# A change to a kernel

A Trainium2 kernel in raw Bass. Each change is traced through the code before it is run; then its result is given, and at the end why.

## The inputs

From the reference program:

~~~python
D_MODEL = 1024
BATCH = 1
SEQ = 256
DEPTH = 2
N_META = 16
NORM_EPS = 1e-6
RWKV_HEADS = 8
RWKV_HEAD_DIM = 64
RWKV_WIDTH = RWKV_HEADS * RWKV_HEAD_DIM
LORA_W = 64
LORA_A = 64
LORA_G = 128
RWKV_IN = 3 * RWKV_WIDTH + LORA_W + LORA_A + LORA_G
GN_EPS = 64e-5
LRU_BLOCKS = 8
LRU_BLOCK = 64
LRU_WIDTH = LRU_BLOCKS * LRU_BLOCK
CONV_WIDTH = 4
LRU_C = 8.0
EVEN_IN = RWKV_IN + 2 * LRU_WIDTH
EVEN_MIX = RWKV_WIDTH + LRU_WIDTH
GLA_HEADS = 4
GLA_DK = 128
GLA_DV = 256
GLA_KEY_WIDTH = GLA_HEADS * GLA_DK
GLA_VAL_WIDTH = GLA_HEADS * GLA_DV
GLA_LORA = 16
GLA_TAU = 16.0
GLA_CHUNK = 64
ODD_IN = 2 * GLA_KEY_WIDTH + 2 * GLA_VAL_WIDTH + GLA_LORA
N_GROUPS = 4
EXPERTS_PER_GROUP = 8
N_EXPERTS = N_GROUPS * EXPERTS_PER_GROUP
TOP_K = 2
EXPERT_FF = 256
N_EVEN = (DEPTH + 1) // 2
N_ODD = DEPTH // 2
kernel_name = 'hybrid_rwkv7_rglru_gla_hmoe'
~~~

The reference program's inputs, by name, type and shape:

~~~text
x: float32 [1, 256, 1024]
meta: float32 [16, 1024]
e_norm: float32 [1, 1024]
e_w_in: float32 [1, 1024, 2816]
e_mu: float32 [1, 1792]
e_decay0: float32 [1, 512]
e_decay_up: float32 [1, 64, 512]
e_iclr0: float32 [1, 512]
e_iclr_up: float32 [1, 64, 512]
e_gate_up: float32 [1, 128, 512]
e_k_k: float32 [1, 512]
e_k_a: float32 [1, 512]
e_r_k: float32 [1, 512]
e_ln_g: float32 [1, 512]
e_ln_b: float32 [1, 512]
e_conv_w: float32 [1, 4, 512]
e_conv_b: float32 [1, 512]
e_lru_wa: float32 [1, 8, 64, 64]
e_lru_ba: float32 [1, 512]
e_lru_wx: float32 [1, 8, 64, 64]
e_lru_bx: float32 [1, 512]
e_lru_lambda: float32 [1, 512]
e_w_out: float32 [1, 1024, 1024]
o_norm: float32 [1, 1024]
o_w_in: float32 [1, 1024, 3088]
o_g_up: float32 [1, 16, 512]
o_g_b: float32 [1, 512]
o_head_gain: float32 [1, 1024]
o_w_out: float32 [1, 1024, 1024]
m_norm: float32 [2, 1024]
m_w_group: float32 [2, 1024, 4]
m_b_group: float32 [2, 4]
m_w_router: float32 [2, 1024, 32]
m_b_router: float32 [2, 32]
m_w_gate: float32 [2, 32, 1024, 256]
m_w_up: float32 [2, 32, 1024, 256]
m_w_down: float32 [2, 32, 256, 1024]
final_norm: float32 [1024]
~~~

## The kernel

This version passes the check below. Parts that the changes do not touch are left out, as marked.

~~~python
from contextlib import ExitStack
import concourse.bass as bass
from concourse import mybir
ALU = mybir.AluOpType
ACT = mybir.ActivationFunctionType
AXX = mybir.AxisListType.X
F32 = mybir.dt.float32
BF16 = mybir.dt.bfloat16
I32 = mybir.dt.int32
U32 = mybir.dt.uint32
P = 128
D = 1024
KD = D // P
META = 16
SEQ = 256
T = META + SEQ
L = 64
NC = 5
TP = NC * L
PAD = TP - T
# ... lines 21 to 23 left out
O_IN = 3088
NE = 32
# ... lines 26 to 31 stand in the diff
TILES = [(META, P), (META + P, P), (0, META)]
PV = {}
# ... lines 34 to 38 left out
    _at += _rows
NPV = _at
# ... lines 41 to 47 stand in the diff
            return ctx.enter_context(nc.sbuf_tensor(name, shape, dt))
        def sem(name):
            return ctx.enter_context(nc.semaphore(name))
        ps = ctx.enter_context(nc.psum_tensor("ps", [P, 8, 512], F32))
        RA = sb("RA", [P, 12288])
        W = sb("W", [P, 21 * SLAB])
        U = sb("U", [P, 8192])
        hT = sb("hT", [P, KD, T])
        ident = sb("ident", [P, P])
# ... lines 57 to 59 left out
        before = sb("before", [P, P])
# ... lines 61 to 67 left out
        slam = sb("slam", [P, 8, 4])
        omka = sb("omka", [P, 4])
        epsb = sb("epsb", [P, 2])
# ... lines 71 to 78 stand in the diff
                n *= d
            v = W[:, first * SLAB:first * SLAB + n]
# ... lines 81 to 85 left out
        def s(name):
            if name not in S:
                S[name] = sem(name)
            return S[name]
# ... lines 90 to 98 left out
        X, XT, YY = (arr(i, NC, 4, L) for i in (3, 4, 5))
# ... lines 100 to 123 left out
        PT = arr(14, 3, 4, L)
# ... lines 125 to 129 left out
        sqG = arr(10, 8, T)
        elast = sb("elast", [P, 4, NC])
# ... lines 132 to 154 stand in the diff
        rsM = rt(T)
        LG = rt(3, NG + NE)
        BI = rt(NG + NE)
        gmax, gsum, v1, v2, w1, w2 = (rt(3) for _ in range(6))
        eg, ohg, sg4 = rt(3, NG), rt(3, NG), rt(3, NG)
# ... lines 160 to 177 stand in the diff
        @block.sync
        def _(sp):
            sp_passes = {-1: 0}
            for n, (t0, cnt) in enumerate(TILES):
                src = a["x"][0, t0 - META:t0 - META + cnt, :] if t0 else a["meta"]
                sp.dma_start(xtok[0:cnt, n, :], src).then_inc(s("ld_x"), 16)
            w_in = a["e_w_in"][0].rearrange("(p k) c -> p k c", k=KD)
            for g in range(11):
                if g >= 6:
                    sp.wait_ge(s("proj_done"), 2 * (g - 5))
                c0 = E_TILES[2 * g] * P
                sp.dma_start(wring[:, g % 6], w_in[:, :, c0:c0 + 2 * P]).then_inc(s(f"ld_w{g % 6}"), 16)
            sp.wait_ge(s("h_ready"), 5)
            sp.dma_start(wout, a["e_w_out"][0].rearrange("(k p) d -> p k d", p=P)).then_inc(s("ld_wout"), 16)
            def experts(y):
# ... lines 193 to 215 stand in the diff
            sp.wait_ge(s("pe_end"), 1)
            w_o = a["o_w_in"][0].rearrange("(p k) c -> p k c", k=KD)
            for g, (c0, w) in enumerate(O_GROUPS):
                if g >= 6:
                    sp.wait_ge(s("o_grp"), g - 5)
# ... lines 221 to 227 stand in the diff
            for n in range(2):
                sp.wait_ge(s("out_set"), n + 1)
                sp.dma_start(out[0, n * P:(n + 1) * P, :], yrow[:, n, 0, :]).then_inc(s("st_out"), 16)
            sp.wait_ge(s("st_out"), 32)
        @block.scalar
        def _(act):
            act_passes = {-1: 0}
            n_link = [0]
            def link(ins):
                n_link[0] += 1
                ins.then_inc(s("act_chain"), 1)
                act.wait_ge(s("act_chain"), n_link[0])
# ... lines 240 to 265 left out
            def evac(n):
                m = E_TILES[n]
                act.wait_ge(s("proj_done"), n + 1)
                src = ps[:, n % 4, 0:T]
                if 14 <= m < 18:
                    dst = xb[:, m - 14, 3:T + 3]
                elif m >= 18:
                    dst = gb[:, m - 18]
                else:
# ... lines 275 to 279 left out
                    dst = raw[:, i % 4, 1:T + 1]
# ... lines 281 to 339 left out
            for n in range(5 * NC):
                act.wait_ge(s("y_done"), n + 1)
                nc.scalar.activation(YY[:, n % NC], ps[:, 4 + n % 2, 0:256].rearrange("p (j v) -> p j v", j=4),
                                     ACT.Copy).then_inc(s("y_evac"), 1)
            for c in range(NC):
# ... lines 345 to 351 left out
                nc.scalar.activation(oT[:, :, c * L:(c + 1) * L], ps[:, 2, 0:256].rearrange("p (j v) -> p j v", j=4),
                                     ACT.Copy).then_inc(s("o_evac"), 1)
# ... lines 354 to 366 left out
            def experts(y):
                p0 = act_passes[y - 1]
# ... lines 369 to 371 left out
                act.dma_start(BI[:, 0:NG], a["m_b_group"][y:y + 1, :].broadcast_to([P, NG])).then_inc(s("ld_bi"), 16)
                act.dma_start(BI[:, NG:], a["m_b_router"][y:y + 1, :].broadcast_to([P, NE])).then_inc(s("ld_bi"), 16)
# ... lines 374 to 413 stand in the diff
            act.dma_start(gupO[:, :], a["o_g_up"][0]).then_inc(s("ld_gupO"), 16)
            norm(2, xnO, rsO, ("h_ready", 10))
            for n in range(29):
                act.wait_ge(s("oproj"), n + 1)
                b = ps[:, n % 4]
                if n == 0:
                    args = (gdT, b[0:16, 0:T], ACT.Copy)
                elif n < 5:
                    args = (qO[:, n - 1, PAD:TP], b[:, 0:T], ACT.Copy)
                elif n < 9:
                    args = (kO[:, n - 5, PAD:TP], b[:, 0:T], ACT.Copy)
                elif n < 21:
                    g, t = (n - 9) // 3, (n - 9) % 3
                    rows = 64 if t == 2 else P
                    args = (Vo[0:rows, t, g * 256:(g + 1) * 256], b[0:rows, 0:256], ACT.Copy)
                else:
                    args = (rr[:, n - 21], b[:, 0:T], ACT.Silu)
# ... lines 431 to 476 left out
        def _(pool):
            pool_passes = {-1: 0}
            n_link = [0]
            def link(ins):
                n_link[0] += 1
                ins.then_inc(s("pool_chain"), 1)
                pool.wait_ge(s("pool_chain"), n_link[0])
            def keep(dst, src, pattern, base, mult=1, op=ALU.is_ge):
                link(pool.affine_select(out=dst, in_=src, pattern=pattern, compare_op=op, fill=0.0, base=base,
                                        channel_multiplier=mult))
# ... lines 487 to 489 left out
            pool.sem_inc(s("consts"), 1)
# ... lines 491 to 500 left out
            for h in range(2):
                r = slice(64 * h, 64 * h + 64)
                for lev in range(6):
                    m = 1 << lev
                    nb = L // (2 * m)
                    dst = m_lev[r, lev, :].rearrange("p (b x r) -> p b x r", x=2, r=m)[:, :, 1, :]
                    one = ones[r, 0:nb * m].rearrange("p (b r) -> p b r", r=m)
                    keep(dst, one, [[-2 * m, nb], [0, m]], 0)
# ... lines 509 to 546 stand in the diff
        @block.tensor
        def _(pe):
# ... lines 549 to 559 left out
            pe.transpose(ps[:, 5, 0:NPV], pvr[0:NPV, :], ident[0:NPV, 0:NPV]).then_inc(s("pv_tr"), 1)
# ... lines 561 to 687 left out
            def out_proj(y):
                pe.wait_ge(s("ld_wout"), 16 * (y + 1))
                pe.wait_ge(s("mix_ready"), y + 1)
                for m in range(KD):
                    if m >= 4:
                        pe.wait_ge(s("res_add"), KD * y + m - 3)
# ... lines 694 to 701 left out
            def experts(y):
                p0 = pe_passes[y - 1]
# ... lines 704 to 722 left out
                for n, t in enumerate(terms):
                    for i, (lhs, rhs) in enumerate(t):
                        ins = pe.matmul(ps[:, 7, n * NE:(n + 1) * NE], lhs, rhs, start=(i == 0), stop=(i == len(t) - 1))
# ... lines 726 to 784 stand in the diff
                        pe.wait_ge(s("y_sum"), n + 1)
# ... lines 786 to 791 left out
                else:
                    pe.wait_ge(s("y_sum"), 4)
                    for n, (t0, cnt) in enumerate(TILES[:2]):
                        for k in range(KD):
# ... lines 796 to 801 stand in the diff
                return
# ... lines 803 to 806 left out
            for g, (c0, w) in enumerate(O_GROUPS):
# ... lines 808 to 817 left out
                for j, (rows, n, lhs, rhs) in enumerate(todo):
# ... lines 819 to 824 left out
                    if j == len(todo) - 1:
                        pe.wait_ge(s("oproj"), unit)
                        pe.sem_inc(s("o_grp"), 1)
# ... lines 828 to 883 left out
        def _(v):
            v_passes = {-1: 0}
            n_link = [0]
            def link(ins):
                n_link[0] += 1
                ins.then_inc(s("dve_chain"), 1)
                v.wait_ge(s("dve_chain"), n_link[0])
# ... lines 891 to 1039 left out
            for n in range(5 * NC):
# ... lines 1041 to 1047 left out
                tt(XT[:, c], XT[:, c], z[:, 1], ALU.subtract).then_inc(s("z_used"), 1)
                if lev < 5:
                    v.wait_ge(s("z_used"), n + 1)
                    v.sem_inc(s("x_set"), 1)
            v.wait_ge(s("pm_done"), NC)
            v.memset(ST, 0.0).then_inc(s("st_set"), 1)
            for c in range(NC):
# ... lines 1055 to 1058 left out
                tt(ST, STn, dlast[:, :, c:c + 1].to_broadcast([P, 4, L]), ALU.mult).then_inc(s("st_set"), 1)
# ... lines 1060 to 1066 left out
            for j in range(4):
                v.wait_ge(s("aux_evac"), 34 + j)
                link(v.reciprocal(root[:, j, 0:T], root[:, j, 0:T]))
                link(tt(oT[:, j, PAD:TP], oT[:, j, PAD:TP], root[:, j, 0:T], ALU.mult))
                link(v.tensor_scalar(oT[:, j, PAD:TP], oT[:, j, PAD:TP], col("ln_g", j), col("ln_b", j), ALU.mult, ALU.add))
# ... lines 1072 to 1083 stand in the diff
                for k in range(KD):
                    stt(out=dst[:, k], in0=hT[:, k], scalar=gains[:, gain, k:k + 1], in1=scratch,
                        op0=ALU.mult, op1=ALU.mult).then_inc(s("xn"), 1)
            def wide3(x, n):
# ... lines 1088 to 1101 stand in the diff
                for n, (_, cnt) in enumerate(TILES):
                    ins = tt(LG[0:cnt, n], ps[0:cnt, 6, n * 36:n * 36 + 36], BI[0:cnt], ALU.add)
                link(ins)
                link(v.tensor_reduce(gmax, LG[:, :, 0:NG], AXX, ALU.max))
                tt(eg, LG[:, :, 0:NG], wide3(gmax, NG), ALU.subtract).then_inc(s("route_in"), 1)
# ... lines 1107 to 1114 left out
                tt(w2, v2, v1, ALU.subtract).then_inc(s("route_in"), 1)
# ... lines 1116 to 1123 left out
                for o, oh in ((O1, oh1), (O2, oh2)):
                    for g in range(NG):
                        ins = tt(o[:, :, 8 * g:8 * g + 8], oh, ohg[:, :, g:g + 1].to_broadcast([P, 3, 8]), ALU.mult)
                link(ins)
                tt(AA, O1, O2, ALU.add).then_inc(s("A_set"), 1)
# ... lines 1129 to 1195 stand in the diff
                        continue
                    v.wait_ge(s(f"ld_y{n}"), 32 * (y + 1))
# ... lines 1198 to 1201 left out
            for i in range(5):
                v.wait_ge(s("h_tr"), i + 6)
                if i < 4:
                    t0 = TILES[i // 2][0]
                    k0 = 4 * (i % 2)
                    dst, src = hT[:, k0:k0 + 4, t0:t0 + P], ps[:, i, :].rearrange("p (k t) -> p k t", k=4)
                else:
                    dst, src = hT[:, :, 0:META], ps[:, 4, 0:P].rearrange("p (k t) -> p k t", k=8)
                tt(dst, dst, src, ALU.add).then_inc(s("h_ready"), 1)
# ... lines 1211 to 1220 left out
            v.sem_inc(s("opads"), 1)
# ... lines 1222 to 1226 left out
            v.tensor_tensor_scan(flat(CU), reset[:, :], flat(LA), 0.0, ALU.mult, ALU.add).then_inc(s("cu_set"), 1)
# ... lines 1228 to 1247 left out
            def pt_add(i):
                v.wait_ge(s("pt_done"), i + 1)
                mask = id64[:, :] if i == 0 else m_lev[:, 6 - i]
                for rows, sl, bk, n in ((slice(0, P), slice(0, 2), 2 * (i % 2), 8), (slice(0, 64), slice(2, 3), 2 * (i % 2) + 1, 4)):
                    dst = (PT if i == 0 else PTt)[rows, sl].rearrange("p s h t -> p (s h) t")
# ... lines 1253 to 1313 left out
def kernel(**inputs):
# ... lines 1315 to 1318 left out
    arrays, args = {}, {}
    for name in _INS:
        x = _np.ascontiguousarray(inputs[name])
# ... lines 1322 to 1329 stand in the diff
~~~

## The check

Each version is built for the chip and then run in the instruction-level simulator with its race detector on. The run must end, and the outputs must be finite and agree with the reference within bounds. A version can fail by a data race, a semaphore race, a deadlock, NaN or inf, wrong values, a read of memory that it has not written, or a refusal by the build. The simulator fills memory that was never written with NaN and refuses most reads of bytes that still belong to an earlier tile.

## Change 1, to the kernel above

~~~diff
--- before.py
+++ after.py
@@ -26,6 +26,7 @@
 NG = 4
 FF = 256
 NPAIR = NE // 2
+NIT = NPAIR // 2
 SLOTS = 64
 SLAB = 4 * TP
 FAR = 4096.0
@@ -41,7 +42,7 @@
 O_GROUPS = [(2048, 16), (0, 256), (256, 256), (512, 256), (768, 256)] + [(1024 + 256 * i, 256) for i in range(4)] \
     + [(2064 + 256 * i, 256) for i in range(4)]
 E_TILES = [14, 15, 16, 17, 18, 19, 20, 21, 12, 13, 4, 5, 6, 7, 0, 1, 2, 3, 8, 9, 10, 11]
-def program(nc, a, out, xn_dram, y_dram, upto=9):
+def program(nc, a, out, y_dram, upto=9):
     ctx = ExitStack()
     with ctx:
         def sb(name, shape, dt=F32):
@@ -71,8 +72,12 @@
         dlast = sb("dlast", [P, 4, NC])
         wr = sb("wr", [P, KD, NG + NE])
         np_i = sb("np_i", [P, 2], I32)
-        iota_i = sb("iota_i", [P, SLOTS], I32)
-        tok_i = sb("tok_i", [P, 3], I32)
+        iota_b = sb("iota_b", [P, SLOTS], BF16)
+        rev = sb("rev", [P, 8])
+        lims = sb("lims", [P, 5])
+        tok_i = sb("tok_i", [P, 4], I32)
+        tok_l = sb("tok_l", [P, 4], I32)
+        tokp = sb("tokp", [P, 2, 4])
         def arr(first, *dims):
             n = 1
             for d in dims:
@@ -132,23 +137,31 @@
         gupO = sb("gupO", [16, 4 * P])
         PLACE = {1: (0, 0), 2: (0, 1), 3: (1, 0), 4: (1, 1), 0: (2, 0)}
         slot_w = [RA[:, 0:12288].rearrange("p (e w) -> p e w", e=2), W[:, 0:12288].rearrange("p (e w) -> p e w", e=2)]
-        xrow = U[:, 0:3 * D].rearrange("p (t d) -> p t d", t=3)
-        yst = U[:, 0:2 * D].rearrange("p (s d) -> p s d", s=2)
-        xg = U[:, 3072:5120].rearrange("p (s d) -> p s d", s=2)
-        xgT = U[:, 5120:7168].rearrange("p (s k t) -> p s k t", s=2, k=KD)
-        sil, hid = U[:, 7168:7424], U[:, 7424:7680]
-        hidT = U[:, 7680:7936].rearrange("p (k t) -> p k t", k=2)
-        R = W[:, 12288:18432].rearrange("p (t e c) -> p t e c", t=3, e=NE)
+        xpart = U[:, 0:3072].bitcast(BF16).rearrange("p (t x d) -> p t x d", t=2, x=3)
+        xmeta = U[0:96, 3072:3584].bitcast(BF16)
+        xgT = U[:, 3584:5632].rearrange("p (k t) -> p k t", k=KD)
+        sil, hid = U[:, 5632:5888], U[:, 5888:6144]
+        hidT = U[:, 6144:6400].rearrange("p (k t) -> p k t", k=2)
+        Rb = U[:, 6400:6656].bitcast(BF16).rearrange("p (t c) -> p t c", t=2)
+        Rm = U[0:96, 6656:6784].bitcast(BF16)
+        tbs = U[:, 6784:6806].rearrange("p (b x) -> p b x", b=2)
+        sel = U[:, 6806:6814].rearrange("p (b x) -> p b x", b=2)
+        ix = U[:, 6816:6818]
+        inext, icur = (U[:, i:i + 2].bitcast(U32) for i in (6820, 6822))
+        wnext, wcur = U[:, 6824:6826], U[:, 6826:6828]
+        yst = W[:, 12288:14336].rearrange("p (s d) -> p s d", s=2)
+        rest = W[:, 14336:17408].rearrange("p (u d) -> p u d", u=6)
         yrow = W[:, 12288:18432].rearrange("p (t x d) -> p t x d", t=3, x=2)
         at = [18432]
         def rt(*dims, dt=F32):
             n = 1
             for d in dims:
                 n *= d
-            v = W[:, at[0]:at[0] + n]
-            at[0] += n
+            w = n if dt != BF16 else (n + 1) // 2
+            v = W[:, at[0]:at[0] + w]
+            at[0] += w
             if dt != F32:
-                v = v.bitcast(dt)
+                v = v.bitcast(dt)[:, 0:n]
             names = " ".join("abcd"[:len(dims)])
             return v.rearrange(f"p ({names}) -> p {names}", **{"abcd"[i]: d for i, d in enumerate(dims)}) \
                 if len(dims) > 1 else v
@@ -160,18 +173,9 @@
         pe4 = rt(3, NG, 8)
         el, oh1, oh2, s8 = (rt(3, 8) for _ in range(4))
         O1, O2, AA, WT, RM = (rt(3, NE) for _ in range(5))
-        cnt = rt(NE)
-        io = rt(SLOTS)
-        tokf = rt(3)
-        lims, cmp5 = rt(5), rt(5)
-        cmx = rt(1)
-        VV = rt(3, NPAIR, 6)
-        TB = rt(NPAIR, 6)
-        K2, WS, GI, SI = (rt(NPAIR) for _ in range(4))
-        GU, SU = rt(NPAIR, dt=U32), rt(NPAIR, dt=U32)
-        gc = [rt(1, dt=U32) for _ in range(2)]
-        sc = [rt(1, dt=U32) for _ in range(2)]
-        wc = [rt(1) for _ in range(2)]
+        RMx = rt(NE)
+        cmp5, cmx = rt(5), rt(1)
+        VV = rt(3, NPAIR, 12, dt=BF16)
         fnb = arr(0, D)
         fss = rt(2)
         assert at[0] <= 19 * SLAB
@@ -193,23 +197,27 @@
                 p0 = sp_passes[y - 1]
                 gate, up = (a[key][y].rearrange("e (p k) f -> p e (k f)", k=KD) for key in ("m_w_gate", "m_w_up"))
                 down = a["m_w_down"][y].rearrange("e (p k) d -> p e (k d)", k=2)
-                def pair(slot, i, uses):
-                    sp.wait_ge(s(f"wfree{slot}"), uses)
-                    sp.dma_start(slot_w[slot][:, :, 0:2048], gate[:, bass.ds(2 * i, 2), :]).then_inc(s(f"ld_gu{slot}"), 16)
-                    sp.dma_start(slot_w[slot][:, :, 2048:4096], up[:, bass.ds(2 * i, 2), :]).then_inc(s(f"ld_gu{slot}"), 16)
-                    sp.dma_start(slot_w[slot][:, :, 4096:6144], down[:, bass.ds(2 * i, 2), :]).then_inc(s(f"ld_d{slot}"), 16)
-                with sp.Fori(0, NPAIR // 2) as n:
+                def pair(slot, i, it):
+                    sp.wait_ge(s("gu_done"), 2 * it + slot + 1)
+                    sp.dma_start(slot_w[slot][:, :, 0:2048], gate[:, bass.ds(i, 2), :]).then_inc(s(f"ld_gu{slot}"), 16)
+                    sp.dma_start(slot_w[slot][:, :, 2048:4096], up[:, bass.ds(i, 2), :]).then_inc(s(f"ld_gu{slot}"), 16)
+                    sp.wait_ge(s("rows_done"), 2 * it + slot + 1)
+                    sp.dma_start(slot_w[slot][:, :, 4096:6144], down[:, bass.ds(i, 2), :]).then_inc(s(f"ld_d{slot}"), 16)
+                first = p0 * NIT
+                pair(0, 0, first)
+                sp.wait_ge(s("res_add"), KD * (y + 1))
+                pair(1, 2, first)
+                with sp.Fori(1, NIT) as n:
                     for slot in range(2):
-                        pair(slot, 2 * n + slot, n + p0 * (NPAIR // 2) + 1 + y)
+                        pair(slot, 4 * n + 2 * slot, n + first)
                 sp.wait_ge(s("npass"), y + 1)
                 passes = sp_passes[y] = sp.value_load(np_i[0:1, y:y + 1], min_val=1, max_val=5)
                 with sp.If(passes > 1):
                     with sp.Fori(1, passes) as q:
-                        with sp.Fori(0, NPAIR // 2) as n:
+                        with sp.Fori(0, NIT) as n:
                             for slot in range(2):
-                                pair(slot, 2 * n + slot, (q + p0) * (NPAIR // 2) + n + 1 + y)
+                                pair(slot, 4 * n + 2 * slot, (q + p0) * NIT + n)
             sp.wait_ge(s("proj_done"), 22)
-            sp.sem_inc(s("wfree0"), 1)
             experts(0)
             if upto < 2:
                 return
@@ -221,7 +229,6 @@
                 sp.dma_start(wring[:, g % 6, :, 0:w], w_o[:, :, c0:c0 + w]).then_inc(s(f"ld_w{g % 6}"), 16)
             sp.dma_start(wout, a["o_w_out"][0].rearrange("(k p) d -> p k d", p=P)).then_inc(s("ld_wout"), 16)
             sp.wait_ge(s("o_grp"), len(O_GROUPS))
-            sp.sem_inc(s("wfree0"), 1)
             experts(1)
             sp.wait_ge(s("pe_end"), 2)
             sp.dma_start(fnb, a["final_norm"].rearrange("(o d) -> o d", o=1).broadcast_to([P, D])).then_inc(s("ld_fn"), 16)
@@ -374,40 +381,60 @@
                 for n, (t0, cnt) in enumerate(TILES):
                     act.wait_ge(s("row_tr"), 3 * y + n + 1)
                     for hf in range(2):
-                        ins = nc.scalar.activation(xrow[0:cnt, n, hf * 512:(hf + 1) * 512], ps[0:cnt, 2 * n + hf, :], ACT.Copy)
-                    ins.then_inc(s("row_set"), 1)
-                    act.wait_ge(s("row_set"), 3 * y + n + 1)
-                    act.dma_start(xn_dram[t0:t0 + cnt, :], xrow[0:cnt, n, :]).then_inc(s("xn_st"), 16)
+                        src, c = ps[0:cnt, 2 * n + hf, :], slice(hf * 512, hf * 512 + 512)
+                        dst = xpart[:, n, 0, c] if n < 2 else xmeta[0:META, c]
+                        nc.scalar.activation(dst, src, ACT.Copy).then_inc(s("part1"), 1)
+                for n in range(3):
+                    for hf in range(2):
+                        act.wait_ge(s("rest1"), 6 * y + 2 * n + hf + 1)
+                        c = slice(hf * 512, hf * 512 + 512)
+                        dst = xpart[:, n, 1, c] if n < 2 else xmeta[32:32 + META, c]
+                        nc.scalar.activation(dst, rest[0:TILES[n][1], 2 * n + hf], ACT.Copy).then_inc(s("part2"), 1)
                 act.wait_ge(s("route_in"), 2 * y + 1)
                 nc.scalar.activation(eg, eg, ACT.Exp).then_inc(s("route_exp"), 1)
                 act.wait_ge(s("route_in"), 2 * y + 2)
                 nc.scalar.activation(w2, w2, ACT.Exp).then_inc(s("route_exp"), 1)
                 act.wait_ge(s("npass"), y + 1)
                 passes = act_passes[y] = act.value_load(np_i[0:1, y:y + 1], min_val=1, max_val=5)
-                act.wait_ge(s("xn_st"), 48 * (y + 1))
+                def gathered(it):
+                    act.wait_ge(s("g_done"), it + 1)
+                    for b in range(2):
+                        ins = nc.scalar.activation(xgT[:, 2 * b:2 * b + 2], ps[:, b, :].rearrange("p (k t) -> p k t", k=2),
+                                                   ACT.Copy)
+                    ins.then_inc(s("xga"), 1)
+                def tables(it):
+                    act.wait_ge(s("tb_done"), it + 1)
+                    nc.scalar.activation(tbs, ps[:, 5, 256:278].rearrange("p (b x) -> p b x", b=2), ACT.Copy) \
+                        .then_inc(s("tb_evac"), 1)
+                def step(it, more):
+                    for b in range(2):
+                        i = 2 * it + b
+                        act.wait_ge(s("gu_done"), i + 3)
+                        nc.scalar.activation(sil, ps[:, 4, 0:FF], ACT.Silu).then_inc(s("sil"), 1)
+                        if b == 1 and more:
+                            gathered(it + 1)
+                        if b == 0 and more:
+                            tables(it + 1)
+                        act.wait_ge(s("ht_done"), i + 1)
+                        nc.scalar.activation(hidT, ps[:, 5, 0:FF].rearrange("p (k t) -> p k t", k=2),
+                                             ACT.Copy).then_inc(s("hte"), 1)
+                        act.wait_ge(s("rows_done"), i + 3)
+                        act.wait_ge(s("idx_set"), i + 1)
+                        act.wait_ge(s(f"y_free{b}"), it + 1)
+                        nc.scalar.activation(yst[:, b, 0:512], ps[:, 6, :], ACT.Copy, scale=wcur[:, b:b + 1]) \
+                            .then_inc(s("ya"), 1)
                 with act.Fori(0, passes) as q:
-                    with act.Fori(0, NPAIR // 2) as n:
-                        for b in range(2):
-                            use = (q + p0) * (NPAIR // 2) + n
-                            i = 2 * use + b
-                            act.wait_ge(s("xt_done"), i + 1)
-                            nc.scalar.activation(xgT[:, b, 0:4], ps[:, 0, :].rearrange("p (k t) -> p k t", k=4),
-                                                 ACT.Copy).then_inc(s("xta"), 1)
-                            act.wait_ge(s("gu_done"), i + 1)
-                            nc.scalar.activation(sil, ps[:, 2, 0:FF], ACT.Silu).then_inc(s("sil"), 1)
-                            act.wait_ge(s("ht_done"), i + 1)
-                            nc.scalar.activation(hidT, ps[:, 3, 0:FF].rearrange("p (k t) -> p k t", k=2),
-                                                 ACT.Copy).then_inc(s("hte"), 1)
-                            act.wait_ge(s("rows_done"), i + 1)
-                            act.wait_ge(s(f"idx_set{b}"), use + 1)
-                            act.wait_ge(s(f"y_st{b}"), use * 16)
-                            nc.scalar.activation(yst[:, b, 0:512], ps[:, 4, :], ACT.Copy, scale=wc[b]) \
-                                .then_inc(s(f"ya{b}"), 1)
+                    tables((q + p0) * NIT)
+                    gathered((q + p0) * NIT)
+                    with act.Fori(0, NIT - 1) as n:
+                        step((q + p0) * NIT + n, True)
+                    step((q + p0) * NIT + NIT - 1, False)
                 act.wait_ge(s("scat"), y + 1)
                 for n, (t0, cnt) in enumerate(TILES):
                     for x in range(2):
                         act.dma_start(yrow[0:cnt, n, x, :], y_dram[x * T + t0:x * T + t0 + cnt, :]) \
                             .then_inc(s(f"ld_y{n}"), 16)
+            act.sem_inc(s("ya"), 1)
             experts(0)
             if upto < 2:
                 return
@@ -509,38 +536,34 @@
                     keep(dst, dst, [[2 * m, nb], [0, m]], m - 1, mult=-1)
                 dst = m_lev1n[r, :].rearrange("p (b x) -> p b x", x=2)[:, :, 0]
                 keep(dst, ones[r, 0:32], [[-2, 32]], -1, op=ALU.is_equal)
-            pool.iota(iota_i[:, :], [[1, SLOTS]], base=0, channel_multiplier=0)
+            for b in range(2):
+                pool.sem_inc(s(f"y_free{b}"), 1)
+            pool.iota(iota_b[:, :], [[1, SLOTS]], base=0, channel_multiplier=0, allow_small_or_imprecise_dtypes=True)
+            for i in range(8):
+                pool.memset(rev[:, i:i + 1], float(8 - i))
+            for i in range(5):
+                pool.memset(lims[:, i:i + 1], float(SLOTS * i))
             for n, (t0, _) in enumerate(TILES):
                 link(pool.iota(tok_i[:, n:n + 1], [[1, 1]], base=t0, channel_multiplier=1))
             pool.sem_inc(s("consts"), 1)
             def experts(y):
                 p0 = pool_passes[y - 1]
-                pool.wait_ge(s("res_add"), KD * (y + 1))
-                link(pool.memset(xg[:, :, :], 0.0))
                 pool.wait_ge(s("npass"), y + 1)
                 passes = pool_passes[y] = pool.value_load(np_i[0:1, y:y + 1], min_val=1, max_val=5)
-                pool.wait_ge(s("xn_st"), 48 * (y + 1))
-                last_row, last_out = pool.to_reg(T - 1), pool.to_reg(2 * T - 1)
+                last_out = pool.to_reg(2 * T - 1)
                 with pool.Fori(0, passes) as q:
-                    with pool.Fori(0, NPAIR // 2) as n:
-                        use = (q + p0) * (NPAIR // 2) + n
+                    with pool.Fori(0, NIT) as n:
+                        it = (q + p0) * NIT + n
                         for b in range(2):
-                            pool.wait_ge(s(f"idx_set{b}"), use + 1)
-                            pool.wait_ge(s("xt_done"), 2 * use)
+                            pool.wait_ge(s("ya"), 2 * it + b + 2)
+                            pool.wait_ge(s("yd"), 2 * it + b + 2)
                             pool.sem_inc(s("pool_go"), 1)
-                            pool.indirect_dma_start(out=xg[:, b, :], out_offset=None, in_=xn_dram,
-                                                    in_offset=bass.IndirectOffsetOnAxis(ap=gc[b], axis=0),
-                                                    bounds_check=last_row, oob_is_err=False).then_inc(s(f"xg_ld{b}"), 16)
-                        for b in range(2):
-                            pool.wait_ge(s(f"ya{b}"), use + 1)
-                            pool.wait_ge(s(f"yd{b}"), use + 1)
-                            pool.sem_inc(s("pool_go"), 1)
-                            pool.indirect_dma_start(out=y_dram, out_offset=bass.IndirectOffsetOnAxis(ap=sc[b], axis=0),
+                            pool.indirect_dma_start(out=y_dram, out_offset=bass.IndirectOffsetOnAxis(ap=icur[:, b:b + 1], axis=0),
                                                     in_=yst[:, b, :], in_offset=None,
                                                     bounds_check=last_out, oob_is_err=False).then_inc(s(f"y_st{b}"), 16)
-                for b in range(2):
-                    pool.wait_ge(s(f"y_st{b}"), (passes + p0) * (16 * NPAIR // 2))
-                pool.nop()
+                        for b in range(2):
+                            pool.wait_ge(s(f"y_st{b}"), it * 16 + 16)
+                            pool.sem_inc(s(f"y_free{b}"), 1)
                 pool.sem_inc(s("scat"), 1)
             for y in range(2 if upto >= 2 else 1):
                 experts(y)
@@ -726,59 +749,68 @@
                 ins.then_inc(s("rk_done"), 1)
                 pe.wait_ge(s("npass"), y + 1)
                 passes = pe_passes[y] = pe.value_load(np_i[0:1, y:y + 1], min_val=1, max_val=5)
-                pe.wait_ge(s("row_set"), 3 * y + 3)
-                with pe.Fori(0, passes) as q:
-                    pe.wait_ge(s("R_set"), q + p0 + 1)
-                    for i in range(NPAIR):
-                        for n, (_, cnt) in enumerate(TILES):
-                            ins = pe.matmul(ps[:, 6, i * 6:i * 6 + 6], R[0:cnt, n, 2 * i:2 * i + 2, :].rearrange(
-                                "p e c -> p (e c)"), VV[0:cnt, n, i, :], start=(n == 0), stop=(n == 2))
-                    ins.then_inc(s("tb_done"), 1)
-                    with pe.Fori(0, NPAIR // 2) as n:
+                pe.wait_ge(s("part2"), 6 * y + 6)
+                pe.wait_ge(s("part3"), 6 * y + 6)
+                def gather(it, n, ks):
+                    for k in ks:
+                        o = ps[:, k // 2, (k % 2) * 256:(k % 2) * 256 + 256]
+                        c = slice(k * P, (k + 1) * P)
+                        for t in range(2):
+                            for x in range(3):
+                                pe.matmul(o, xpart[:, t, x, c], Rb[:, t], start=(t == 0 and x == 0), stop=False)
+                        ins = pe.matmul(o, xmeta[:, c], Rm, start=False, stop=True)
+                    if ks[-1] == KD - 1:
+                        ins.then_inc(s("g_done"), 1)
+                    else:
                         for b in range(2):
-                            use = (q + p0) * (NPAIR // 2) + n
-                            i = 2 * use + b
-                            w = slot_w[b]
-                            pe.wait_ge(s(f"xg_ld{b}"), use * 16 + 16)
-                            pe.wait_ge(s("xta"), i)
-                            pe.wait_ge(s("xtd"), i)
-                            for k in range(KD):
-                                ins = pe.transpose(ps[:, k // 4, (k % 4) * P:(k % 4) * P + P],
-                                                   xg[:, b, k * P:(k + 1) * P], ident[:, :])
-                            ins.then_inc(s("xt_done"), 1)
-                            pe.wait_ge(s("xta"), i + 1)
-                            pe.wait_ge(s("xtd"), i + 1)
-                            pe.wait_ge(s(f"ld_gu{b}"), use * 32 + 32)
-                            pe.wait_ge(s("hid"), i)
-                            for k in range(KD):
+                            for t, cnt in ((0, P), (1, P), (2, META)):
+                                lhs = Rb[:, t, b * P:(b + 1) * P] if t < 2 else Rm[0:META, b * P:(b + 1) * P]
+                                ins = pe.matmul(ps[:, 5, 256 + 11 * b:267 + 11 * b], lhs, VV[0:cnt, t, bass.ds(2 * n + b, 1), 0:11]
+                                                .rearrange("p a x -> p (a x)"), start=(t == 0), stop=(t == 2))
+                        ins.then_inc(s("tb_done"), 1)
+                def step(it, n, more):
+                    for b in range(2):
+                        i = 2 * it + b
+                        w = slot_w[b]
+                        if b == 0:
+                            pe.wait_ge(s("xga"), it + 1)
+                            pe.wait_ge(s("xgd"), it + 1)
+                        pe.wait_ge(s(f"ld_gu{b}"), it * 32 + 32)
+                        for k in range(KD):
+                            for e in range(2):
+                                r = slice(64 * e, 64 * e + 64)
+                                gu = w[:, e, 0:4096].rearrange("p (x k f) -> p x k f", x=2, k=KD)
+                                ins = pe.matmul(ps[r, 4, :], xgT[:, k, b * P + 64 * e:b * P + 64 * e + 64], gu[:, :, k, :],
+                                                start=(k == 0), stop=(k == KD - 1))
+                        ins.then_inc(s("gu_done"), 1)
+                        if more:
+                            if b == 0:
+                                pe.wait_ge(s("R_set"), it + 2)
+                            gather(it + 1, n + 1, range(4 * b, 4 * b + 4))
+                        pe.wait_ge(s("hid"), i + 1)
+                        if more and b == 0:
+                            pe.wait_ge(s("tb_evac"), it + 2)
+                        for k in range(2):
+                            ins = pe.transpose(ps[:, 5, k * P:(k + 1) * P], hid[:, k::2], ident[:, :])
+                        ins.then_inc(s("ht_done"), 1)
+                        pe.wait_ge(s("hte"), i + 1)
+                        pe.wait_ge(s(f"ld_d{b}"), it * 16 + 16)
+                        pe.wait_ge(s("ya"), i + 1)
+                        pe.wait_ge(s("yd"), i + 1)
+                        for hf in range(2):
+                            for k in range(2):
                                 for e in range(2):
                                     r = slice(64 * e, 64 * e + 64)
-                                    gu = w[:, e, 0:4096].rearrange("p (x k f) -> p x k f", x=2, k=KD)
-                                    ins = pe.matmul(ps[r, 2, :], xgT[:, b, k, r], gu[:, :, k, :],
-                                                    start=(k == 0), stop=(k == KD - 1))
-                            ins.then_inc(s("gu_done"), 1)
-                            pe.wait_ge(s("hid"), i + 1)
-                            pe.wait_ge(s("hte"), i)
-                            for k in range(2):
-                                ins = pe.transpose(ps[:, 3, k * P:(k + 1) * P], hid[:, k::2], ident[:, :])
-                            ins.then_inc(s("ht_done"), 1)
-                            pe.wait_ge(s("hte"), i + 1)
-                            pe.wait_ge(s(f"ld_d{b}"), use * 16 + 16)
-                            if b == 0:
-                                pe.wait_ge(s("ya1"), use)
-                                pe.wait_ge(s("yd1"), use)
-                            else:
-                                pe.wait_ge(s("ya0"), use + 1)
-                                pe.wait_ge(s("yd0"), use + 1)
-                            for hf in range(2):
-                                for k in range(2):
-                                    for e in range(2):
-                                        r = slice(64 * e, 64 * e + 64)
-                                        dn = w[:, e, 4096 + k * D + hf * 512:4096 + k * D + hf * 512 + 512]
-                                        ins = pe.matmul(ps[r, 4 + hf, :], hidT[:, k, r], dn, start=(k == 0), stop=(k == 1))
-                            ins.then_inc(s("rows_done"), 1)
-                            pe.wait_ge(s("rows_done"), i + 1)
-                            pe.sem_inc(s(f"wfree{b}"), 1)
+                                    dn = w[:, e, 4096 + k * D + hf * 512:4096 + k * D + hf * 512 + 512]
+                                    ins = pe.matmul(ps[r, 6 + hf, :], hidT[:, k, r], dn, start=(k == 0), stop=(k == 1))
+                        ins.then_inc(s("rows_done"), 1)
+                with pe.Fori(0, passes) as q:
+                    pe.wait_ge(s("R_set"), (q + p0) * NIT + 1)
+                    gather((q + p0) * NIT, 0, range(0, 4))
+                    gather((q + p0) * NIT, 0, range(4, 8))
+                    with pe.Fori(0, NIT - 1) as n:
+                        step((q + p0) * NIT + n, n, True)
+                    step((q + p0) * NIT + NIT - 1, NIT - 1, False)
                 pe.sem_inc(s("pe_end"), 1)
                 if y == 0:
                     for n, (t0, cnt) in enumerate(TILES):
@@ -796,6 +828,8 @@
                             ins = pe.transpose(ps[:, 2 * n + k // 4, (k % 4) * P:(k % 4) * P + P],
                                                hT[:, k, t0:t0 + P], ident[:, :])
                         ins.then_inc(s("hr_done"), 1)
+            pe.sem_inc(s("gu_done"), 2)
+            pe.sem_inc(s("rows_done"), 2)
             out_proj(0)
             experts(0)
             if upto < 2:
@@ -1072,12 +1106,16 @@
                 link(tt(oT[:, j, PAD:TP], oT[:, j, PAD:TP], BV[:, j, PAD:TP], ALU.add))
                 ins = tt(mixT[:, j], oT[:, j, PAD:TP], GT[:, j, PAD:TP], ALU.mult)
             ins.then_inc(s("mix_ready"), 1)
+            link(v.tensor_scalar(tok_l[:, :], tok_i[:, :], 15, None, ALU.bitwise_and))
+            link(v.tensor_copy(tokp[:, 0], tok_i[:, :]))
+            link(v.tensor_copy(tokp[:, 1], tok_l[:, :]))
+            link(tt(tokp[:, 0], tokp[:, 0], tokp[:, 1], ALU.subtract))
+            v.sem_inc(s("yd"), 1)
             def res_add(y):
                 for m in range(KD):
                     v.wait_ge(s("res_done"), KD * y + m + 1)
                     tt(hT[:, m], hT[:, m], ps[:, m % 4, 0:T], ALU.add).then_inc(s("res_add"), 1)
                 v.wait_ge(s("res_add"), KD * (y + 1))
-                v.sem_inc(s("wfree1"), 1)
             def norm(i, gain, scratch, dst):
                 v.wait_ge(s("nrs"), i)
                 link(v.reciprocal(scratch, scratch))
@@ -1088,14 +1126,19 @@
                 return x.unsqueeze(2).to_broadcast([P, 3, n])
             def first_max(dst, src, top, n, tmp):
                 link(tt(tmp, src, wide3(top, n), ALU.is_equal))
-                for i in range(n):
-                    ins = v.tensor_scalar(tmp[:, :, i], tmp[:, :, i], float(n - i), None, ALU.mult)
-                link(ins)
+                link(tt(tmp, tmp, rev[:, 8 - n:].unsqueeze(1).to_broadcast([P, 3, n]), ALU.mult))
                 link(v.tensor_reduce(gsum, tmp, AXX, ALU.max))
                 link(tt(dst, tmp, wide3(gsum, n), ALU.is_equal))
             def experts(y):
                 p0 = v_passes[y - 1]
                 norm(2 * y + 1, 2 + y, rsM, xnE)
+                link(v.memset(xmeta, 0.0))
+                for n, (_, cnt) in enumerate(TILES):
+                    for hf in range(2):
+                        v.wait_ge(s("part1"), 6 * y + 2 * n + hf + 1)
+                        c = slice(hf * 512, hf * 512 + 512)
+                        one = xpart[:, n, 0, c] if n < 2 else xmeta[0:META, c]
+                        tt(rest[0:cnt, 2 * n + hf], ps[0:cnt, 2 * n + hf, :], one, ALU.subtract).then_inc(s("rest1"), 1)
                 v.wait_ge(s("lg_done"), y + 1)
                 v.wait_ge(s("ld_bi"), 32 * (y + 1))
                 link(v.memset(LG, 0.0))
@@ -1129,67 +1172,102 @@
                 link(tt(WT, O1, wide3(w1, NE), ALU.mult))
                 link(tt(pe4.rearrange("p t g e -> p t (g e)"), O2, wide3(w2, NE), ALU.mult))
                 link(tt(WT, WT, pe4.rearrange("p t g e -> p t (g e)"), ALU.add))
-                v.tensor_copy(io, iota_i[:, :])
-                v.tensor_copy(tokf, tok_i[:, :])
-                for i in range(5):
-                    ins = v.memset(lims[:, i:i + 1], float(SLOTS * i))
-                link(ins)
-                v.tensor_copy(VV[:, :, :, 0], wide3(tokf, NPAIR))
-                v.memset(VV[:, :, :, 1], 1.0)
-                v.tensor_copy(VV[:, :, :, 2:4], O2.rearrange("p t (i x) -> p t i x", x=2))
-                link(v.tensor_copy(VV[:, :, :, 4:6], WT.rearrange("p t (i x) -> p t i x", x=2)))
+                for n, (_, cnt) in enumerate(TILES):
+                    for hf in range(2):
+                        v.wait_ge(s("part2"), 6 * y + 2 * n + hf + 1)
+                        c = slice(hf * 512, hf * 512 + 512)
+                        two = xpart[:, n, 1, c] if n < 2 else xmeta[32:32 + META, c]
+                        three = xpart[:, n, 2, c] if n < 2 else xmeta[64:64 + META, c]
+                        tt(three, rest[0:cnt, 2 * n + hf], two, ALU.subtract).then_inc(s("part3"), 1)
+                pw = pe4.rearrange("p t g e -> p t (g e)")
+                cols = VV.rearrange("p t i x -> p (t i) x")
+                wt = WT.rearrange("p t (i x) -> p (t i) x", x=2)
+                w4 = pw.rearrange("p t (i x) -> p (t i) x", x=2)
+                o2 = O2.rearrange("p t (i x) -> p (t i) x", x=2)
+                for n in range(3):
+                    v.tensor_scalar(VV[:, n, :, 0], O2[:, n, 0:NPAIR], 0.0, tokp[:, 0, n:n + 1], ALU.mult, ALU.add)
+                    v.tensor_scalar(VV[:, n, :, 1], O2[:, n, 0:NPAIR], 0.0, tokp[:, 1, n:n + 1], ALU.mult, ALU.add)
+                v.memset(VV[:, :, :, 2], 1.0)
+                for x in range(2):
+                    v.tensor_copy(cols[:, :, 3 + 4 * x], o2[:, :, x])
+                    link(v.tensor_copy(cols[:, :, 4 + 4 * x], wt[:, :, x]))
+                    link(tt(w4[:, :, x], wt[:, :, x], cols[:, :, 4 + 4 * x], ALU.subtract))
+                    link(v.tensor_copy(cols[:, :, 5 + 4 * x], w4[:, :, x]))
+                    link(tt(cols[:, :, 6 + 4 * x], w4[:, :, x], cols[:, :, 5 + 4 * x], ALU.subtract))
                 v.wait_ge(s("rk_done"), y + 1)
                 link(v.tensor_reduce(cmx, ps[:, 7, 96:128], AXX, ALU.max))
                 link(stt(out=RM, in0=ps[:, 7, 0:96].rearrange("p (t e) -> p t e", t=3), scalar=1.0, in1=AA,
                          op0=ALU.add, op1=ALU.mult))
                 link(v.tensor_scalar(RM, RM, -1.0, None, ALU.add))
-                link(v.tensor_scalar(cmp5, lims, cmx, None, ALU.is_lt))
+                link(v.memset(RMx, -1.0))
+                for x in range(3):
+                    ins = v.tensor_copy(RMx[32 * x:32 * x + META], RM[0:META, 2])
+                link(ins)
+                link(v.tensor_scalar(cmp5, lims[:, :], cmx, None, ALU.is_lt))
                 link(v.tensor_reduce(cmx, cmp5, AXX, ALU.add))
                 v.tensor_copy(np_i[:, y:y + 1], cmx).then_inc(s("npass"), 1)
                 v.wait_ge(s("npass"), y + 1)
                 passes = v_passes[y] = v.value_load(np_i[0:1, y:y + 1], min_val=1, max_val=5)
-                with v.Fori(0, passes) as q:
-                    for n in range(3):
-                        ins = tt(R[:, n], io.unsqueeze(1).to_broadcast([P, NE, SLOTS]),
-                                 RM[:, n].unsqueeze(2).to_broadcast([P, NE, SLOTS]), ALU.is_equal)
-                    ins.then_inc(s("R_set"), 1)
-                    v.wait_ge(s("tb_done"), q + p0 + 1)
-                    v.tensor_scalar(RM, RM, float(-SLOTS), None, ALU.add).then_inc(s("tbl"), 1)
-                    v.tensor_copy(TB.rearrange("p i x -> p (i x)"), ps[:, 6, 0:6 * NPAIR]).then_inc(s("tbl"), 1)
-                    v.wait_ge(s("tbl"), (q + p0) * 6 + 2)
+                def onehot(n):
+                    for t in range(2):
+                        tt(Rb[:, t].rearrange("p (e c) -> p e c", e=4), iota_b[:, :].unsqueeze(1).to_broadcast([P, 4, SLOTS]),
+                           RM[:, t, bass.ds(4 * n, 4)].unsqueeze(2).to_broadcast([P, 4, SLOTS]), ALU.is_equal)
+                    tt(Rm.rearrange("p (e c) -> p e c", e=4), iota_b[0:96, :].unsqueeze(1).to_broadcast([96, 4, SLOTS]),
+                       RMx[0:96, bass.ds(4 * n, 4)].unsqueeze(2).to_broadcast([96, 4, SLOTS]), ALU.is_equal) \
+                        .then_inc(s("R_set"), 1)
+                def gathered(it):
+                    v.wait_ge(s("g_done"), it + 1)
+                    for b in range(2):
+                        ins = v.tensor_copy(xgT[:, 4 + 2 * b:6 + 2 * b], ps[:, 2 + b, :].rearrange("p (k t) -> p k t", k=2))
+                    ins.then_inc(s("xgd"), 1)
+                def tables(it):
+                    v.wait_ge(s("tb_evac"), it + 1)
                     for h in range(2):
                         r = slice(64 * h, 64 * h + 64)
-                        v.tensor_copy(K2[r], TB[r, :, 2 + h])
-                        v.tensor_copy(WS[r], TB[r, :, 4 + h])
-                    stt(out=GI, in0=TB[:, :, 1], scalar=-FAR, in1=TB[:, :, 0], op0=ALU.mult, op1=ALU.add) \
-                        .then_inc(s("tbl"), 1)
-                    v.wait_ge(s("tbl"), (q + p0) * 6 + 3)
-                    v.tensor_scalar(GI, GI, FAR, None, ALU.add).then_inc(s("tbl"), 1)
-                    v.wait_ge(s("tbl"), (q + p0) * 6 + 4)
-                    v.tensor_copy(GU, GI)
-                    stt(out=SI, in0=K2, scalar=float(T), in1=GI, op0=ALU.mult, op1=ALU.add).then_inc(s("tbl"), 1)
-                    v.wait_ge(s("tbl"), (q + p0) * 6 + 5)
-                    v.tensor_copy(SU, SI).then_inc(s("tbl"), 1)
-                    with v.Fori(0, NPAIR // 2) as n:
-                        use = (q + p0) * (NPAIR // 2) + n
-                        for b in range(2):
-                            v.wait_ge(s("tbl"), (q + p0) * 6 + 6)
-                            v.wait_ge(s(f"xg_ld{b}"), use * 16)
-                            v.wait_ge(s(f"y_st{b}"), use * 16)
-                            v.tensor_copy(gc[b], GU[:, bass.ds(2 * n + b, 1)])
-                            v.tensor_copy(sc[b], SU[:, bass.ds(2 * n + b, 1)])
-                            v.tensor_copy(wc[b], WS[:, bass.ds(2 * n + b, 1)]).then_inc(s(f"idx_set{b}"), 1)
-                        for b in range(2):
-                            i = 2 * use + b
-                            v.wait_ge(s("xt_done"), i + 1)
-                            v.tensor_copy(xgT[:, b, 4:8], ps[:, 1, :].rearrange("p (k t) -> p k t", k=4)) \
-                                .then_inc(s("xtd"), 1)
-                            v.wait_ge(s("sil"), i + 1)
-                            tt(hid, sil, ps[:, 2, FF:2 * FF], ALU.mult).then_inc(s("hid"), 1)
-                            v.wait_ge(s("rows_done"), i + 1)
-                            v.wait_ge(s(f"idx_set{b}"), use + 1)
-                            v.tensor_scalar(yst[:, b, 512:1024], ps[:, 5, :], wc[b], None, ALU.mult) \
-                                .then_inc(s(f"yd{b}"), 1)
+                        v.tensor_copy(sel[r], tbs[r, :, 3 + 4 * h:7 + 4 * h])
+                    tt(ix, tbs[:, :, 0], tbs[:, :, 1], ALU.add).then_inc(s("tbl"), 1)
+                    v.wait_ge(s("tbl"), it * 6 + 1)
+                    stt(out=ix, in0=tbs[:, :, 2], scalar=-FAR, in1=ix, op0=ALU.mult, op1=ALU.add).then_inc(s("tbl"), 1)
+                    v.wait_ge(s("tbl"), it * 6 + 2)
+                    stt(out=ix, in0=sel[:, :, 0], scalar=float(T), in1=ix, op0=ALU.mult, op1=ALU.add).then_inc(s("tbl"), 1)
+                    v.tensor_reduce(wnext, sel[:, :, 1:4], AXX, ALU.add)
+                    v.wait_ge(s("tbl"), it * 6 + 3)
+                    v.tensor_scalar(ix, ix, FAR, None, ALU.add).then_inc(s("tbl"), 1)
+                    v.wait_ge(s("tbl"), it * 6 + 4)
+                    v.tensor_copy(inext, ix).then_inc(s("tbl"), 1)
+                def step(it, n, more):
+                    if more:
+                        v.wait_ge(s("g_done"), it + 1)
+                        onehot(n + 1)
+                    for b in range(2):
+                        v.wait_ge(s(f"y_free{b}"), it + 1)
+                        if b == 0:
+                            v.wait_ge(s("tbl"), it * 6 + 5)
+                        v.tensor_copy(icur[:, b:b + 1], inext[:, b:b + 1])
+                        v.tensor_copy(wcur[:, b:b + 1], wnext[:, b:b + 1]).then_inc(s("idx_set"), 1)
+                    v.wait_ge(s("idx_set"), 2 * it + 2)
+                    v.tensor_copy(ix, ix).then_inc(s("tbl"), 1)
+                    for b in range(2):
+                        i = 2 * it + b
+                        v.wait_ge(s("sil"), i + 1)
+                        tt(hid, sil, ps[:, 4, FF:2 * FF], ALU.mult).then_inc(s("hid"), 1)
+                        if b == 1 and more:
+                            gathered(it + 1)
+                        if b == 0 and more:
+                            v.wait_ge(s("tbl"), it * 6 + 6)
+                            tables(it + 1)
+                        v.wait_ge(s("rows_done"), i + 3)
+                        v.tensor_scalar(yst[:, b, 512:1024], ps[:, 7, :], wcur[:, b:b + 1], None, ALU.mult) \
+                            .then_inc(s("yd"), 1)
+                with v.Fori(0, passes) as q:
+                    onehot(0)
+                    tables((q + p0) * NIT)
+                    gathered((q + p0) * NIT)
+                    with v.Fori(0, NIT - 1) as n:
+                        step((q + p0) * NIT + n, n, True)
+                    step((q + p0) * NIT + NIT - 1, NIT - 1, False)
+                    link(v.tensor_scalar(RM, RM, float(-SLOTS), None, ALU.add))
+                    link(v.tensor_scalar(RMx, RMx, float(-SLOTS), None, ALU.add))
                 for n, (t0, cnt) in enumerate(TILES):
                     if y == 1 and n == 2:
                         v.wait_ge(s(f"ld_y{n}"), 32 * (y + 1))
@@ -1322,8 +1400,7 @@
         arrays[f"in_{name}_dram"] = x
         args[name] = nc.dram_tensor(f"in_{name}_dram", x.shape, mybir.dt.from_np(x.dtype), kind="ExternalInput").ap()
     out = nc.dram_tensor("out_0_dram", (1, SEQ, D), F32, kind="ExternalOutput").ap()
-    xn_rows = nc.dram_tensor("xn_rows", (T, D), F32).ap()
     y_rows = nc.dram_tensor("y_rows", (2 * T, D), F32).ap()
-    program(nc, args, out, xn_rows, y_rows)
+    program(nc, args, out, y_rows)
     r = _run(nc, [arrays], core_ids=[0])
     return r.results[0]["out_0_dram"]
~~~

### Trace

1. Hunks in order.
 - Constants and signature: `NIT = NPAIR // 2` (8); `xn_dram` removed.
 - Small buffers: `iota_b` bf16, `rev`, `lims`, `tok_i` widened to 4 columns, `tok_l`, `tokp`.
 - Views: `xpart`, `xmeta`, `xgT`, `Rb`, `Rm`, `tbs` and index views in U; `yst` and `rest` in W from 12288; `rt` learns bf16.
 - Routing temporaries: `RMx`, bf16 `VV`.
 - SP: `pair` waits on `gu_done` and `rows_done`; `wfree*` is gone.
 - ACT: row copies into `xpart`/`xmeta` (`part1`, `part2`), then `tables`, `gathered`, `step`; `ya` starts with one increment.
 - Pool: `y_free*` seeds, constants, scatter only.
 - PE: the gather becomes matmuls into banks 0 to 3, tables go to bank 5 from column 256, gate/up to bank 4, rows to banks 6 and 7; `gu_done` and `rows_done` get seeds of 2.
 - Vector: token split, `xmeta` memset, `rest`, third parts, `VV`, `RMx`, `onehot`, `tables`, `step`.
 - Host: one DRAM tensor fewer.

2. Sizes in U. `xpart` is 2·3·1024 = 6144 bf16, or 3072 words; `xmeta` 1024 bf16 = 512 words; `xgT` 8·256 = 2048 words, 3584 to 5632; `Rb` 2·256 bf16 = 256 words; `Rm` 128 words; `tbs` 22 words. The last view ends at 6828 of 8192. `yst` takes 2048 words and `rest` 3072, ending at 17408, below the `rt` base 18432. These fit.

3. Weight slots: can `pair` overwrite weights still being read? At use it=1, slot 0 it waits `gu_done >= 3`, which is the seed 2 plus the matmuls of it=0, slot 0. Slot 1 waits 4. For down, `rows_done >= 2*it + slot + 1` counts the same way. At it=0 the thresholds 1 and 2 are met by the seeds, and the loads are held by `proj_done` 22 for slot 0 and `res_add` for slot 1. The last use of a pass, it=7, waits 15 and 16 in the same pattern. The counts agree.

4. The old PE lines `pe.wait_ge(s("rows_done"), i + 1)` and `wfree` are removed, so `pe.sem_inc(s("pe_end"), 1)` may precede completion of the last down matmuls. What does `pe_end` release? After layer 1, `fnb` loads W[0:1024], inside slot 1's gate columns. Those gate matmuls ended before `hid`, which PE waited for. The unfinished down matmuls read columns from 4096 up in each expert, which is disjoint. After layer 0, `wring` is loaded; its definition is left out, so its overlap stays open.

5. Step handshakes, first trip, it=0. PE waits `xga`, `xgd` >= 1, fills bank 4, then waits `R_set >= 2`. Vector's `step` issues `onehot(1)` after `g_done >= 1`, so `Rb` is not rewritten under the first gather, and its tables are issued ahead of that increment. PE then waits `hid >= 1` and `tb_evac >= 2` before transposing into bank 5. ACT calls `tables(1)` before its `ht_done` wait, so there is no cycle. For rows, `ya >= 1` and `yd >= 1` come from the seeds. Pool waits 2 and 3, then frees `y_free` to 2, which vector needs at it=1. A middle trip, it=3, repeats with `R_set >= 5`, `tb_evac >= 5`, `y_free >= 4`. At it=7 `more` is False and no gather is pending. The waits balance.

6. Index semaphores: six `tbl` increments per use, five in `tables` and one from `v.tensor_copy(ix, ix)`. `tables(it + 1)` starts at `it * 6 + 6`, so base 6(it+1) holds. `icur` is rewritten only after `y_free >= it + 1`, given after the scatter's full 16 increments.

7. `tok_i` has 4 columns, while the loop writes `tok_i[:, n:n+1]` for three tiles. `v.tensor_scalar(tok_l[:, :], tok_i[:, :], 15, None, ALU.bitwise_and)` reads all four. Does column 3 spoil anything? As an int32, a NaN bit pattern converts to a finite number, and only `tokp[:, 0, n]`, `tokp[:, 1, n]` with n < 3 are read afterwards. No result depends on it. It is an unwritten read that a strict memory check could object to, but NaN fill alone would not show it through an integer view.

8. Row parts in PSUM. ACT reads bank 2n+hf and increments `part1` on completion; vector waits `6 * y + 2 * n + hf + 1` before reading that bank. ACT meanwhile moves to the next bank. Engines therefore do not share a bank here.

9. Now the meta rows. Vector runs `norm(2 * y + 1, 2 + y, rsM, xnE)`, whose last instructions each increment `xn`, and only then `link(v.memset(xmeta, 0.0))`. The memset covers partitions 0 to 95 and all 1024 columns. ACT writes `xmeta[0:META, c]` at n=2 in its first loop. Question: what makes that write follow the memset?

10. ACT's printed wait there is `act.wait_ge(s("row_tr"), 3 * y + n + 1)`. The row transposes need the normalised activations, announced by `xn`, which fires before the memset. The memset's own increment is `dve_chain`, vector's private chain in `link`, which makes vector wait for itself only.

11. Could a left-out PE wait before `row_tr` supply the edge? Vector's next increment after the memset is `rest1`, a new name that no printed PE line waits on; ACT waits on it only in its second loop, after both `xmeta` writes. Anything later from vector, such as `route_in` or `A_set`, lies behind the wait for `part1` = 6y+6, which is ACT's own second `xmeta` write. Were `row_tr` tied to such an increment, the engines would wait in a circle. So no later vector signal orders the pair here.

12. The two writes touch the same bytes, partitions 0 to 15, from two engines. The Trainium skill's overview says engines run in parallel and are ordered only by semaphores, so unsynchronised access to one memory is a hazard. In time the memset probably lands first, since PE must transpose three tiles, but nothing enforces it. If it landed late, the first parts of the meta rows would be zeroed.

13. `rest` is written earlier than the old `R` was, in W 14336 to 17408. Whether `xnE` lies there is not printed, so no finding rests on it.

14. Operand rules: partition starts 0, 32 and 64 in `xmeta` and `RMx` are quadrant starts. Pool touches no PSUM. `VV` holds token values split into multiples of 16 up to 256 plus a remainder, exact in bf16, and weights in three parts. Nothing here points to wrong values.

15. Weighing: step 7's read comes earlier, but it is an integer read whose result is unused. Step 9's unordered writes exist on every schedule in both layers, and a detector that goes by ordering should report them the first time experts run. The forecast is a data race on `xmeta` between vector's memset and ACT's copy.

Verdict before the run: it fails with a data race (chance of passing: 18 in 100).

### Result

The version read memory that it had not written, or went out of bounds.

~~~text
RuntimeError: Attempt to read data for sbuf tensor tok_i (id: 31) accessed memory that's partially uninitialized
~~~

## Trying a fix

Step 7 already found this read. The message names `tok_i`: it was widened to 4 columns, the `TILES` loop writes columns 0 to 2, and the `bitwise_and` reads all 4. The repair returns `tok_i` to 3 columns and narrows `tok_l` and `tokp` to 3, so every full-width read is covered.

~~~diff
--- before.py
+++ after.py
@@ -76,7 +76,7 @@
         rev = sb("rev", [P, 8])
         lims = sb("lims", [P, 5])
-        tok_i = sb("tok_i", [P, 4], I32)
-        tok_l = sb("tok_l", [P, 4], I32)
-        tokp = sb("tokp", [P, 2, 4])
+        tok_i = sb("tok_i", [P, 3], I32)
+        tok_l = sb("tok_l", [P, 3], I32)
+        tokp = sb("tokp", [P, 2, 3])
         def arr(first, *dims):
             n = 1
~~~

Three `iota` calls fill all of the narrowed `tok_i`, and the `and`, copies and subtraction cover matching shapes. Later reads use only columns 0 to 2, and no more SBUF is taken. The main risk is a second fault that the first stopped from showing: the unordered `xmeta` memset and ACT copy of steps 9 to 12, which this patch leaves alone. That makes a failure somewhat likelier than a pass. Chance of passing: 42 in 100.

The patched version failed with a data race.

~~~text
RaceCondition: Single-core race (core 0)
WRITE(U) without proper synchronization with prior op WRITE(U) which is DVE instruction #293, but this WRITE is only synchronized with DVE instructions through #292.
Prior Instruction I-5200 : DVE Memset out=[dt.uint32@U_set+3072:[[8192, 96], [1, 512]]] mode=Const constant=0  update:S[dve_chain]++1
Current Instruction I-656 : ACT Activation wait:S[row_tr]>=3 out=[dt.bfloat16@U_set+6144:[[16384, 16], [1, 512]]] in=[dt.float32@ps_set+2048:[[4096, 16], [1, 512]], 0, 1, 0] func=ActivationFunctionType.Copy  update:S[part1]++1
~~~

### A second try, on top of the first

The first fault is gone: the `tok_i` message no longer appears, and another fault that it hid now shows. Steps 9 to 12 foretold it. Instruction I-5200 is vector's memset of `xmeta`, U words 3072 to 3583 on 96 partitions, DVE #293. I-656 is ACT's `Copy` into `xmeta[0:META]`, bf16 offset 6144, the same word 3072. Its wait `row_tr` >= 3 reaches DVE only through #292, likely the last `xn` operation of `norm`. The memset's own increment goes to `dve_chain`, on which ACT never waits. A repair has to give ACT an edge from the memset's completion. After `link` has waited, vector can raise a new semaphore that ACT awaits before the copies. That leaves the memset in place, whereas moving it before `norm` would rest on left-out users of U.

~~~diff
--- before.py
+++ after.py
@@ -381,4 +381,5 @@
                 for n, (t0, cnt) in enumerate(TILES):
                     act.wait_ge(s("row_tr"), 3 * y + n + 1)
+                    act.wait_ge(s("xm_set"), y + 1)
                     for hf in range(2):
                         src, c = ps[0:cnt, 2 * n + hf, :], slice(hf * 512, hf * 512 + 512)
@@ -1134,4 +1135,5 @@
                 norm(2 * y + 1, 2 + y, rsM, xnE)
                 link(v.memset(xmeta, 0.0))
+                v.sem_inc(s("xm_set"), 1)
                 for n, (_, cnt) in enumerate(TILES):
                     for hf in range(2):
~~~

The memset completes before vector raises `xm_set` to y + 1, so both rounds of ACT's `xmeta` copies follow it in each layer. Vector needs only `norm` to reach the memset, so the new wait closes no circle. One semaphore is added. What remains is a later hidden fault in the expert loop or the reuse of W and U. The printed counts balance, which favours a pass moderately. Chance of passing: 62 in 100.

The patched version passed the check.

The runs confirm both cures: the `tok_i` read and the `xmeta` race are gone, though nothing was run on a chip. The new wait orders more than needed, since only n=2 writes `xmeta`; the copies for n=0 and n=1 now also wait for a memset that they do not need. "The printed counts balance" is false for `dve_chain` beyond one pass: `link` inside `v.Fori(0, passes)` counts once. For the same reason "The memset completes before vector raises `xm_set` to y + 1" is sure in layer 1 only if layer 0 took one pass: otherwise `dve_chain` already stands above the count that the memset's `link` waits for, and `v.sem_inc(s("xm_set"), 1)` can come before the memset is done. That place also needs mending; this pass does not prove it.

## Why change 1 failed

The first rule comes from the check: every byte that a vector instruction like this `tensor_scalar` reads must have been written, whether or not its result is used. Before the change `tok_i` had three columns, matching the loop, and that protected the full-width read. This fault harms only the checker: the operations are elementwise and later code takes `tokp[:, 0, n:n+1]` and `tokp[:, 1, n:n+1]` with n at most 2.

The second rule is that two engines may write the same bytes only when a semaphore orders them. A wait on an earlier instruction of an engine says nothing about a later one, and an increment that only its own engine waits on orders no other engine unless that engine, after the wait, raises a semaphore that the other awaits. Before the change the rows went to `xrow`, with no vector memset beside them, so this pair of writes did not exist.

The trace in hindsight. Step 7 had the unwritten column and the reading line, then dropped them: "NaN fill alone would not show it through an integer view". It granted that a strict memory check could object, but then weighed only whether a NaN would show, though the check separately lists reading unwritten memory. Step 15 repeated this with "an integer read whose result is unused", although it placed the read earlier. Three trips against four columns made the failure certain on every schedule.

Steps 9 to 12 hold: the second run reported their race once the read was mended.

No step visited `link(v.tensor_scalar(RM, ...))` inside `v.Fori(0, passes)`. `n_link` is counted once, when Python builds the loop body, while the increment of `dve_chain` repeats each pass, so with two or more passes the wait is met early, and later `link` waits inherit the surplus. That is likely a further fault, shown by no run; the patched version keeps it.

Step 14 checked that partition starts are quadrant starts, but not that inputs agree. For the meta rows, `tt(three, rest[0:cnt, 2 * n + hf], two, ALU.subtract)` reads SBUF at partitions 0 and 32. The Trainium skill's page on VectorE describes a possible hang for inputs in different quadrants and says the compiler back end refuses such a `tensor_tensor`. The check passed the patched version all the same, so neither the hang nor the refusal showed here.

To carry over. When a buffer is widened and a full-width read is added, count the columns its writers fill against the columns read; an unused result does not excuse an unwritten operand under this check.
